# A change to a kernel

A Trainium2 kernel in Tile. Each change is traced through the code before it is run; then its result is given, and at the end why.

## The inputs

From the reference program:

~~~python
D_MODEL = 2048
BATCH = 1
SEQ = 512
DEPTH = 2
HEAD_DIM_A = 128
N_HEADS_A = D_MODEL // (2 * HEAD_DIM_A)
WIDTH_A = N_HEADS_A * HEAD_DIM_A
CONV_K = 5
CHUNK = 64
WIDTH_B = D_MODEL // 2
S5_GROUP_CH = 16
N_GROUPS_B = WIDTH_B // S5_GROUP_CH
S5_STATE = 64
DT_MIN = 0.001
DT_MAX = 0.1
RMS_EPS = 1e-6
COL_QKV = 3 * WIDTH_A
COL_ZA = WIDTH_A
COL_BETA = 2 * N_HEADS_A
COL_ALPHA = 2 * N_HEADS_A
COL_U = WIDTH_B
COL_ZB = WIDTH_B
COL_GATES = 2 * D_MODEL
PROJ_WIDTH = COL_QKV + COL_ZA + COL_BETA + COL_ALPHA + COL_U + COL_ZB + COL_GATES
SPLIT_POINTS = list(np.cumsum([COL_QKV, COL_ZA, COL_BETA, COL_ALPHA, COL_U, COL_ZB]).tolist())
kernel_name = "hybrid_gdn_s5_bidir_encoder"
~~~

The reference program's inputs, by name, type and shape:

~~~text
x: float32 [1, 512, 2048]
ln_g: float32 [2, 2048]
w_in: float32 [2, 2048, 10272]
conv_w: float32 [2, 5, 3072]
a_log: float32 [2, 2, 8]
dt_bias: float32 [2, 2, 8]
head_norm_g: float32 [2, 128]
lam_re: float32 [2, 2, 64, 64]
lam_im: float32 [2, 2, 64, 64]
log_dt: float32 [2, 2, 64]
b_re: float32 [2, 2, 64, 64, 16]
b_im: float32 [2, 2, 64, 64, 16]
c_re: float32 [2, 2, 64, 16, 64]
c_im: float32 [2, 2, 64, 16, 64]
d_skip: float32 [2, 1024]
w_glu: float32 [2, 1024, 1024]
b_glu: float32 [2, 1024]
w_pa: float32 [2, 1024, 2048]
w_pb: float32 [2, 1024, 2048]
b_gate: float32 [2, 4096]
w_out: float32 [2, 2048, 2048]
final_g: float32 [2048]
~~~

## The kernel

This version passes the check below. Parts that the changes do not touch are left out, as marked.

~~~python
from contextlib import ExitStack, nullcontext
import numpy as np
import concourse.bass as bass
import concourse.tile as tile
from concourse import mybir
from concourse._compat import with_exitstack
F32 = mybir.dt.float32
F32R = mybir.dt.float32r
I32 = mybir.dt.int32
AF = mybir.ActivationFunctionType
ALU = mybir.AluOpType
AX = mybir.AxisListType
PSUM = bass.MemoryType.PSUM
DRAM = bass.MemoryType.DRAM
D = 2048
SEQ = 512
DEPTH = 2
KT = D // 128
NH = 8
CH = 64
NCH = SEQ // CH
EPS = 1e-6
NG = 64
T_U, T_Q, T_K, T_V, T_ZA, T_ZB, T_GA, T_GB, N_CT = 0, 8, 16, 24, 32, 40, 48, 64, 80
MAGIC = 12582912.0
PRIO = 30000
XIN = 3
RAW = 2
CLB = 4
MB = 1
KFB = 1
N_Z0 = 46
YIN = 6
FILLS = (2, 3, 4)
X0 = 12
RGB = 2
WARM = 8
START_ENGINES = {mybir.EngineType.PE, mybir.EngineType.DVE, mybir.EngineType.Activation, mybir.EngineType.SP}
START = ("x0 h0 w0,0,4 s0 p0,1 x1 h1 p0,1 s1 w1,0,8 p1,2 x2 x3 h2 p0,1 p1,1 h3 p0,1 p1,1 s2 w0,4,4 "
# ... lines 40 to 44 left out
def _bc(ap, shape):
    return ap.to_broadcast(shape)
def _split(nc, hi, lo, src):
    nc.scalar.copy(out=hi, in_=src)
    nc.vector.tensor_tensor(out=lo, in0=src, in1=hi.bitcast(F32), op=ALU.subtract)
def _rsqrt(nc, pool, out, a, tag, bufs=None):
    shape = list(a.shape)
    t = pool.tile(shape, F32, name="rt_" + tag, tag=tag, bufs=bufs)
    nc.scalar.activation(out=t, in_=a, func=AF.Sqrt)
    nc.vector.reciprocal(out=out, in_=t)
    nc.vector.tensor_tensor(out=t, in0=out, in1=out, op=ALU.mult)
    nc.vector.tensor_tensor(out=t, in0=t, in1=a, op=ALU.mult)
    nc.vector.tensor_scalar(out=t, in0=t, scalar1=-0.5, scalar2=1.5, op0=ALU.mult, op1=ALU.add)
    nc.vector.tensor_tensor(out=out, in0=out, in1=t, op=ALU.mult)
def _dense(c, w, nk, hi, lo):
    gen = _dense_steps(c, w, nk, hi, lo)
    while True:
        try:
            next(gen)
        except StopIteration as e:
            return e.value
def _weights(c, w):
    n = w.shape[1]
    with c.tc.high_priority(offset=PRIO):
        raw = c.stage.tile([128, 8, 128], F32, name="w_raw", tag="w_raw", bufs=RAW)[:, 0:n]
        c.nc.sync.dma_start(out=raw, in_=w)
        wh = c.stage.tile([128, 8, 128], F32R, name="w_hi", tag="w_hi")[:, 0:n]
        wl = c.stage.tile([128, 8, 128], F32R, name="w_lo", tag="w_lo")[:, 0:n]
        _split(c.nc, wh, wl, raw)
    return wh, wl
class _Fill:
    def __init__(self, gen):
        self.gen = gen
    def run(self, n=None):
        while n is None or n > 0:
            if next(self.gen, self) is self:
                return
            n = n and n - 1
def _steps(c, acc, nk, unit, hi, lo):
    k = 0
    while k < nk:
        wh, wl = unit(k)
        for q in range(wh.shape[1]):
            c.nc.tensor.matmul(acc, wh[:, q, :], lo(k), start=k == 0, stop=False)
            c.nc.tensor.matmul(acc, wh[:, q, :], hi(k), start=False, stop=False)
            c.nc.tensor.matmul(acc, wl[:, q, :], hi(k), start=False, stop=k == nk - 1)
            k += 1
            yield
def _dense_steps(c, w, nk, hi, lo, unit=None, pool=None):
    acc = (pool or c.psd).tile([128, SEQ], F32, name="acc", tag="acc")
    yield from _steps(c, acc, nk, unit or (lambda k: _weights(c, w[:, k:k + 8, :])), hi, lo)
    return acc
def _sum_sq(c, ps, acc, t0, n, first):
    for t in range(n):
        c.nc.tensor.matmul(ps[:, t:t + 1], acc[:, (t0 + t) * 128:(t0 + t + 1) * 128], c.ones,
                           start=first and t == 0, stop=True, skip_group_check=True)
def _rsqrt_mean(c, ps, n):
    a = c.tmp.tile([128, 4], F32, name="ss_a", tag="ss_a")[:, 0:n]
    c.nc.vector.tensor_scalar(out=a, in0=ps, scalar1=1.0 / D, scalar2=EPS, op0=ALU.mult, op1=ALU.add)
    r = c.tmp.tile([128, 4], F32, name="ss_r", tag="ss_r")[:, 0:n]
    c.nc.gpsimd.tensor_tensor(out=r, in0=a, in1=_bc(c.mhalf, [128, n]), op=ALU.pow)
    return r
def _spread(c, pb, r, n):
    for t in range(n):
        c.nc.tensor.matmul(pb[:, t * 128:(t + 1) * 128], _bc(r[:, t:t + 1], [128, 128]), c.ident, start=True, stop=True)
def _rstd(c, acc, out):
    ps = c.psq.tile([128, 4], F32, name="ps_ss", tag="psq")
    _sum_sq(c, ps, acc, 0, 4, True)
    r = _rsqrt_mean(c, ps, 4)
    pb = c.psq.tile([128, SEQ], F32, name="ps_sb", tag="psq")
    _spread(c, pb, r, 4)
    c.nc.scalar.copy(out=out, in_=pb)
def _scaled_parts(c, x, g, hi, lo):
    c.nc.scalar.activation(out=hi, in_=x, func=AF.Copy, scale=g)
    c.nc.vector.scalar_tensor_tensor(out=lo, in0=x, scalar=g, in1=hi.bitcast(F32), op0=ALU.mult, op1=ALU.subtract)
def _add_squares(c, pool, k, x, acc):
    if k == 0:
        c.nc.scalar.activation(out=acc, in_=x, func=AF.Square)
    else:
        sq = pool.tile([128, SEQ], F32, name="sq", tag="t1")
        c.nc.scalar.activation(out=sq, in_=x, func=AF.Square)
        c.nc.vector.tensor_tensor(out=acc, in0=acc, in1=sq, op=ALU.add)
def _gates(c, w, hi, lo):
    nc = c.nc
    acc = c.psd.tile([128, SEQ], F32, name="acc", tag="acc")[0:64]
    with c.tc.high_priority(offset=PRIO):
        raw = c.stage.tile([128, KT, 32], F32, name="w_raw", tag="w_raw", bufs=RAW)
        nc.sync.dma_start(out=raw, in_=w)
        ws = c.stage.tile([128, KT, 64], F32R, name="w_hi", tag="w_hi")
# ... lines 134 to 137 left out
    with c.tc.high_priority(offset=PRIO):
        s = c.tmp.tile([128, SEQ], F32, name="ba", tag="t2")[0:64]
        nc.vector.tensor_tensor(out=s, in0=acc, in1=c.rstd[0:64], op=ALU.mult)
        ba = c.psq.tile([128, SEQ], F32, name="ps_ba", tag="psq")
        nc.tensor.matmul(ba, c.sum2, s, start=True, stop=True)
    return ba
def _rows(c, l, ba):
    nc = c.nc
    i = c.i
    with c.tc.tile_pool(name=f"rows{l}", bufs=1, side="right", reuse_waits="tile") as rp:
        A, B = slice(64, 128), slice(0, 64)
        par = rp.tile([128, 2], F32, name="dt_par")
        chmask = rp.tile([128, SEQ], F32, name="chmask")
        c.q.dma_start(out=chmask, in_=i["chmask"])
        c.q.dma_start(out=par, in_=i["dt_par"][l])
        beta = rp.tile([64, SEQ], F32, name="beta")
        nc.scalar.activation(out=beta, in_=ba[B], func=AF.Sigmoid)
        for d in range(2):
            c.q.dma_start(out=c.d_beta[l][d], in_=beta[32 * d:32 * d + 8, :])
        nega = rp.tile([128, 1], F32, name="nega")
        nc.scalar.activation(out=nega[A], in_=par[A, 1:2], func=AF.Exp)
        nc.vector.tensor_scalar(out=nega[A], in0=nega[A], scalar1=-1.0, scalar2=None, op0=ALU.mult)
        x = rp.tile([128, SEQ], F32, name="sp_x")
        nc.vector.tensor_scalar(out=x[A], in0=ba[A], scalar1=par[A, 0:1], scalar2=None, op0=ALU.add)
        e = rp.tile([128, SEQ], F32, name="sp_e")
        nc.scalar.activation(out=e[A], in_=x[A], func=AF.Abs)
        nc.scalar.activation(out=e[A], in_=e[A], func=AF.Exp, scale=-1.0)
        s = rp.tile([128, SEQ], F32, name="sp_s")
        nc.vector.tensor_scalar(out=s[A], in0=e[A], scalar1=2.0, scalar2=None, op0=ALU.add)
        nc.vector.reciprocal(out=s[A], in_=s[A])
        nc.vector.tensor_tensor(out=s[A], in0=s[A], in1=e[A], op=ALU.mult)
        s2 = e
        nc.vector.tensor_tensor(out=s2[A], in0=s[A], in1=s[A], op=ALU.mult)
        p = rp.tile([128, SEQ], F32, name="sp_p")
        nc.vector.tensor_scalar(out=p[A], in0=s2[A], scalar1=2.0 / 17, scalar2=None, op0=ALU.mult)
        for m in (15, 13, 11, 9, 7, 5, 3):
            nc.vector.scalar_tensor_tensor(out=p[A], in0=p[A], scalar=2.0 / m, in1=s2[A], op0=ALU.add, op1=ALU.mult)
        nc.vector.scalar_tensor_tensor(out=p[A], in0=p[A], scalar=2.0, in1=s[A], op0=ALU.add, op1=ALU.mult)
        nc.vector.scalar_tensor_tensor(out=p[A], in0=x[A], scalar=0.0, in1=p[A], op0=ALU.max, op1=ALU.add)
        R = rp.tile([128, SEQ], F32, name="r_tr")
        nc.vector.tensor_scalar(out=R[A], in0=p[A], scalar1=nega[A], scalar2=None, op0=ALU.mult)
        gc = x
        nc.vector.tensor_tensor_scan(out=gc[64:96, :], data0=chmask[64:96, :], data1=R[64:96, :], initial=0.0,
                                     op0=ALU.mult, op1=ALU.add)
        nc.vector.tensor_tensor_scan(out=gc[96:128, ::-1], data0=chmask[96:128, :], data1=R[96:128, ::-1],
                                     initial=0.0, op0=ALU.mult, op1=ALU.add)
        eg = s
        nc.scalar.activation(out=eg[A], in_=gc[A], func=AF.Exp)
        nc.scalar.copy(out=c.egr[B], in_=eg[A])
        nc.vector.tensor_tensor(out=c.egr[A], in0=eg[A], in1=c.egr[B].bitcast(F32), op=ALU.subtract)
        gv = gc.rearrange("p (n c) -> p n c", c=CH)
        dv = e.rearrange("p (n c) -> p n c", c=CH)
        for lo_, at in ((64, CH - 1), (96, 0)):
            S = slice(lo_, lo_ + 32)
            nc.vector.tensor_tensor(out=dv[S], in0=_bc(gv[S, :, at:at + 1], [32, NCH, CH]), in1=gv[S], op=ALU.subtract)
        nc.scalar.activation(out=R[B], in_=e[A], func=AF.Exp)
        ps = c.psq.tile([128, SEQ], F32, name="ps_rt", tag="psq")
        for t in range(4):
            nc.tensor.transpose(ps[:, t * 128:(t + 1) * 128], R[:, t * 128:(t + 1) * 128], c.ident)
        nc.vector.tensor_copy(out=c.gtok.rearrange("p t r -> p (t r)"), in_=ps)
        g = c.gtok[:, :, 64:128].rearrange("p t (d r) -> p t d r", d=2)[:, :, :, 0:8]
        gp = [c.gpart[:, q].rearrange("p t (d r) -> p t d r", d=2) for q in range(2)]
        for d in range(2):
            nc.scalar.copy(out=c.gph[:, :, d], in_=g[:, :, d])
            nc.vector.tensor_copy(out=gp[0][:, :, d], in_=c.gph[:, :, d].bitcast(F32))
            nc.vector.tensor_tensor(out=gp[1][:, :, d], in0=g[:, :, d], in1=gp[0][:, :, d], op=ALU.subtract)
def _halves(c, out, w, x, start, stop):
    for r in (slice(0, 64), slice(64, 128)):
        c.nc.tensor.matmul(out[r], w[:, r], x, start=start, stop=stop)
def _exp_poly(nc, pool, out, x, tag):
    shape = list(x.shape)
    n = pool.tile(shape, F32, name=f"ex_n{tag}", tag="ex_n")
    r = pool.tile(shape, F32, name=f"ex_r{tag}", tag="ex_r")
    p = pool.tile(shape, F32, name=f"ex_p{tag}", tag="ex_p")
    V = nc.vector
# ... lines 213 to 225 left out
def _sincos(nc, pool, s_out, c_out, x, tag):
    shape = list(x.shape)
    V = nc.vector
    mk = lambda nm: pool.tile(shape, F32, name=f"{nm}{tag}", tag=nm)
# ... lines 230 to 247 left out
    cq, sq = n, r2
# ... lines 249 to 260 left out
def _s5_tables(c, l):
    nc, tc, i = c.nc, c.tc, c.i
    V = nc.vector
    LOH, HIH = slice(0, 64), slice(64, 128)
    with tc.tile_pool(name=f"s5t_{l}", bufs=1, reuse_waits="tile") as pp, \
            tc.tile_pool(name=f"pst_{l}", bufs=1, space=PSUM, reuse_waits="tile") as pst:
        lam = pp.tile([128, 3, 64], F32, name="lam_in")
        b_in = pp.tile([128, 2, 128, 16], F32, name="b_in")
# ... lines 269 to 272 left out
        mk = lambda nm: pp.tile([128, 64], F32, name=nm)
        re, im, ld = lam[:, 0], lam[:, 1], lam[:, 2]
        dt, t0, t1, mag = mk("p_dt"), mk("p_t0"), mk("p_t1"), mk("p_mag")
        w = pp.tile([128, 4, 2, 64], F32, name="p_w")
# ... lines 277 to 300 left out
        ps = pst.tile([128, 4, 128], F32, name="ps_w")
        for k in range(4):
            nc.tensor.transpose(ps[:, k], w[:, k].rearrange("g r p -> g (r p)"), c.ident)
        lr = pp.tile([128, 9, 128], F32, name="lam_r")
        lq = pp.tile([128, 9, 128], F32, name="lam_q")
        f = pp.tile([128, 2, 128], F32, name="p_f")
        V.memset(lr[:, 0], 1.0)
        V.memset(lq[:, 0], 0.0)
        nc.scalar.copy(out=lr[:, 1], in_=ps[:, 0])
        nc.scalar.copy(out=lq[:, 1], in_=ps[:, 1])
        nc.scalar.copy(out=f, in_=ps[:, 2:4])
        p0 = pp.tile([128, 4, 128], F32, name="p_w0")
        p1 = pp.tile([128, 4, 128], F32, name="p_w1")
# ... lines 314 to 323 left out
        te = pp.tile([128, 2, 8, 128], F32, name="lam_e")
        to = pp.tile([128, 2, 9, 128], F32, name="lam_o")
        l8 = pp.tile([128, 3, 2, 2, NG], F32, name="lam_8")
# ... lines 327 to 351 left out
def _s5(ctx, c, l):
    nc, tc, i = c.nc, c.tc, c.i
    V = nc.vector
    HG = NG // 2
    _s5_tables(c, l)
    pss = ctx.enter_context(tc.tile_pool(name=f"pss{l}", bufs=3, space=PSUM, reuse_waits="tile"))
    LOH, HIH = slice(0, 64), slice(64, 128)
    for hf in range(2):
        with ExitStack() as es:
            sp = es.enter_context(tc.tile_pool(name=f"s5_{l}_{hf}", bufs=1, reuse_waits="tile"))
            H = sp.tile([128, 2, HG, 65], F32, name="h_st")
            lo_ = sp.tile([128, 2, 9, 64], F32, name="lam_o")
            bp = sp.tile([128, 65, 16], F32, name="b_bar")
            l8 = sp.tile([128, 3, 2, 2, HG], F32, name="lam_8")
            es2 = ExitStack()
            wk = es2.enter_context(tc.tile_pool(name=f"s5e_{l}_{hf}", bufs=2, reuse_waits="tile"))
            le = wk.tile([128, 2, 8, 64], F32, name="lam_e", bufs=1)
            bs = wk.tile([128, 64, 16], F32, name="b_swap", bufs=1)
# ... lines 370 to 379 left out
            def gen(out, a, b, lam, cs, kn):
                W = [128, 8, kn, 16]
                t = wk.tile([128, 8, 9, 16], F32, name="g_t", tag="g_t", bufs=1)[:, :, 0:kn, :]
                p, q = [lam[:, z, :, cs].rearrange("p k g -> p g k").unsqueeze(3) for z in range(2)]
                V.tensor_tensor(out=out, in0=_bc(a.unsqueeze(2), W), in1=_bc(p, W), op=ALU.mult)
                V.tensor_tensor(out=t, in0=_bc(b.unsqueeze(2), W), in1=_bc(q, W), op=ALU.mult)
                V.tensor_tensor(out=out, in0=out, in1=t, op=ALU.add)
            def load_u(j):
                u = wk.tile([128, 8, 64], F32, name="u_ch", tag="u_ch")
                c.q.dma_start(out=u.rearrange("p g n -> p (g n)"),
                              in_=c.d_u[l][j].rearrange("s (c g) n -> (s c) (g n)", g=8))
                return u
            h0 = H[:, 0, 0, 0:1]
            for q in range(8):
# ... lines 394 to 397 left out
                E = wk.tile([128, 8, 8, 16], F32, name="e_m", tag="e_m")
                gen(E, bp[:, cs], bs[:, cs], le, cs, 8)
                et = wk.tile([128, 2, 4, 128], F32, name="e_t", tag="e_t")
                pt = [pss.tile([128, 4, 128], F32, name="ps_et", tag="ps") for _ in range(2)]
# ... lines 402 to 406 left out
                pe = pss.tile([128, 2, 4, 64], F32, name="ps_e", tag="ps")
# ... lines 408 to 414 left out
            wk = es.enter_context(tc.tile_pool(name=f"s5o_{l}_{hf}", bufs=2, reuse_waits="tile"))
            def advance(out, x, lam, a, b):
                lr_, li_ = lam
                V.tensor_tensor(out=a, in0=lr_, in1=x, op=ALU.mult)
                V.tensor_tensor(out=b[LOH], in0=li_[HIH], in1=x[HIH], op=ALU.mult)
                V.tensor_tensor(out=b[HIH], in0=li_[LOH], in1=x[LOH], op=ALU.mult)
                V.tensor_tensor(out=a, in0=a, in1=b, op=ALU.add)
                V.tensor_tensor(out=out, in0=out, in1=a, op=ALU.add)
            def both(n):
                base = H[:, 0, 0, n:n + 1]
                return bass.AP(tensor=base.tensor, offset=base.offset,
                               ap=[list(base.ap[0]), [HG * 65 + 64 - 2 * n, 2], [65, HG]])
            def many(first, k, step, count):
                m = {8: 0, 16: 1}[k]
                for d in range(2):
                    for g0 in range(0, HG, 16):
                        gs = slice(g0, g0 + 16)
                        at = lambda n: H[:, d, gs, n:n + (count - 1) * step + 1:step] if d == 0 else \
                            H[:, d, gs, 64 - n - (count - 1) * step:65 - n:step]
                        t = wk.tile([128, 2, 576], F32, name="st_m", tag="g_t", bufs=1)
                        W = [128, 16, count]
                        a, b = [t[:, z, 0:16 * count].rearrange("p (g n) -> p g n", g=16) for z in range(2)]
                        advance(at(first), at(first - k // 8), [_bc(l8[:, m, z, d, gs].unsqueeze(2), W) for z in range(2)], a, b)
            many(2, 8, 2, 31)
            many(4, 16, 4, 15)
            for n in range(4, 60, 4):
                t = wk.tile([128, 2, 2, HG], F32, name="st_t", tag="g_t", bufs=1)
# ... lines 442 to 445 left out
            def kernels(jl):
                j = hf * 4 + jl
                u = load_u(j)
                ci = wk.tile([128, 2, 2, 8, 16], F32, name="c_in", tag="c_in", bufs=1)
                c.q.dma_start(out=ci, in_=i["s5_c"][l, j])
                nc.scalar.mul(out=ci[HIH], in_=ci[HIH], mul=-1.0)
                kf = wk.tile([128, 2, 15, 16], F32, name="k_f", tag="k_f", bufs=KFB)
                V.tensor_tensor(out=kf[:, :, 7], in0=_bc(c.eye16.unsqueeze(1), [128, 2, 16]),
                                in1=_bc(c.dsk[:, j * 2:j * 2 + 2].unsqueeze(2), [128, 2, 16]), op=ALU.mult)
                C = []
                pk = pss.tile([128, 2, 2, 8, 16], F32, name="ps_k", tag="ps")
                for q in range(2):
                    cs = slice(jl * 16 + q * 8, jl * 16 + q * 8 + 8)
                    cm = wk.tile([128, 8, 9, 16], F32, name=f"c_l{q}", tag="c_l", bufs=CLB)
                    gen(cm, ci[:, 0, q], ci[:, 1, q], lo_, cs, 9)
                    C.append(cm)
                    for d in range(2):
                        for g in range(4):
                            at = cs.start + 4 * d + g
                            nc.tensor.matmul(pk[32 * g:32 * g + 32, d, q], bp[:, at:at + 2].rearrange("p g c -> p (g c)"),
                                             cm[:, 4 * d + g, d:d + 8, :], start=True, stop=True)
                nc.scalar.copy(out=kf[:, :, 8:15], in_=pk[:, 0, :, 1:8])
                nc.scalar.copy(out=kf[:, :, 0:7], in_=pk[:, 1, :, 0:7])
                V.tensor_tensor(out=kf[:, :, 7], in0=kf[:, :, 7], in1=pk[:, 0, :, 0], op=ALU.add)
                V.tensor_tensor(out=kf[:, :, 7], in0=kf[:, :, 7], in1=pk[:, 1, :, 7], op=ALU.add)
                c.q.dma_start(out=c.d_k[l][j].rearrange("q g c k -> (g c) q k"), in_=kf.rearrange("p q k c -> p q (k c)"))
                M = wk.tile([128, 8, 8, 16], F32, name="m_l", tag="m_l", bufs=MB)
                for s_ in range(8):
                    c.q.dma_start(out=M[s_ * 16:(s_ + 1) * 16].rearrange("p g t c -> p g (t c)"),
                                  in_=c.d_k[l][j][:, :, 0:16, (7 - s_) * 16:(15 - s_) * 16].rearrange("q g c k -> c (q g) k"))
                return u, C, M
            def outputs(jl, u, C, M):
                j = hf * 4 + jl
                py = pss.tile([128, 8, 64], F32, name="ps_y", tag="ps")
                for g in range(8):
                    gg, q, gq = jl * 8 + g, g // 4, g % 4
                    _halves(c, py[:, g, :], C[q][:, gq, 1:9, :].rearrange("p t c -> p (t c)"), H[:, 0, gg, 0:64], True, False)
                    _halves(c, py[:, g, :], C[q][:, 4 + gq, 0:8, :].rearrange("p t c -> p (t c)"), H[:, 1, gg, 1:65], False, False)
                    _halves(c, py[:, g, :], M[:, g].rearrange("p t c -> p (t c)"), u[:, g, :], False, True)
                ys = wk.tile([128, 8, 64], F32, name="y_s", tag="y_s", bufs=1)
                nc.scalar.activation(out=ys, in_=py, func=AF.Gelu_apprx_tanh)
                c.q.dma_start(out=c.d_y[l][j].rearrange("t c g n -> (t c) (g n)"), in_=ys.rearrange("p g n -> p (g n)"))
            ready = [kernels(0)]
            for jl in range(4):
                if jl < 3:
                    ready.append(kernels(jl + 1))
                outputs(jl, *ready[jl])
def _conv_silu(c, acc, cw):
    nc = c.nc
    pre = c.tmp.tile([128, SEQ], F32, name="cv_pre", tag="t0")
    nc.vector.tensor_tensor(out=pre, in0=acc, in1=c.rstd, op=ALU.mult)
    y = c.tmp.tile([128, SEQ], F32, name="cv_y", tag="t1")
    nc.scalar.activation(out=y, in_=pre, func=AF.Copy, scale=cw[:, 2:3])
    for tap, (o0, o1, i0) in {0: (2, 512, 0), 1: (1, 512, 0), 3: (0, 511, 1), 4: (0, 510, 2)}.items():
        nc.vector.scalar_tensor_tensor(out=y[:, o0:o1], in0=pre[:, i0:i0 + o1 - o0], scalar=cw[:, tap:tap + 1],
                                       in1=y[:, o0:o1], op0=ALU.mult, op1=ALU.add)
    nc.scalar.activation(out=pre, in_=y, func=AF.Silu)
    return pre
def _qk_norms(c, ss):
    nc = c.nc
    sr = c.tmp.tile([128, 128], F32, name="qk_s", tag="qk_s", bufs=1)
    nc.vector.tensor_copy(out=sr, in_=ss)
    ps = c.psq.tile([128, 4, 32], F32, name="ps_qt", tag="psq")
    nc.tensor.transpose(ps.rearrange("p t r -> p (t r)"), sr, c.ident)
    a = c.tmp.tile([128, 4, 16], F32, name="qk_a", tag="qk_a", bufs=1)
    nc.vector.tensor_scalar(out=a, in0=ps[:, :, 0:16], scalar1=EPS, scalar2=None, op0=ALU.add)
    rs = c.tmp.tile([128, 4, 16], F32, name="qk_rs", tag="qk_rs", bufs=1)
    _rsqrt(nc, c.tmp, rs, a, "qk_t", bufs=1)
    nc.vector.tensor_scalar(out=c.rq, in0=rs[:, :, 8:16], scalar1=128.0 ** -0.5, scalar2=None, op0=ALU.mult)
    pt = c.psq.tile([8, SEQ], F32, name="ps_rk", tag="psq")
    for t in range(4):
        nc.tensor.transpose(pt[:, t * 128:(t + 1) * 128], rs[:, t, 0:8], c.ident)
    nc.scalar.copy(out=c.rsr[0:8], in_=pt)
    nc.vector.tensor_tensor(out=c.rsr[64:72], in0=pt, in1=c.rsr[0:8].bitcast(F32), op=ALU.subtract)
def _qkv(c, l, hi, lo):
    nc, tc = c.nc, c.tc
    w = c.i["w_in"]
    ss = c.psq.tile([128, 128], F32, name="ps_qk", tag="psq")
    order = [(kind, h) for h in range(NH) for kind in (1, 0)] + [(2, h) for h in range(NH)]
    for kind, h in order:
        if (kind, h) == (2, 0):
            _qk_norms(c, ss)
        ct = (T_Q, T_K, T_V)[kind] + h
        acc = _dense(c, w[l, ct], KT, hi, lo)
        with tc.high_priority(offset=3 * PRIO):
            y = _conv_silu(c, acc, c.cw[:, kind * 8 + h, :])
            if kind == 2:
                pt = c.psq.tile([128, 4, 128], F32, name="ps_v", tag="psq")
                for t in range(4):
                    nc.tensor.transpose(pt[:, t, :], y[:, t * 128:(t + 1) * 128], c.ident)
                vt = c.tmp.tile([128, 4, 128], F32, name="v_t", tag="t1")
                nc.scalar.copy(out=vt, in_=pt)
                c.q.dma_start(out=c.d_v[l][:, :, h, :].rearrange("t p d -> p t d"), in_=vt)
            else:
                row = h if kind == 1 else 8 + h
                c.q.dma_start(out=c.d_qk[l][h, :, 1 - kind, :], in_=y)
                sq = c.tmp.tile([128, SEQ], F32, name="qk_sq", tag="t2")
                nc.scalar.activation(out=sq, in_=y, func=AF.Square)
                for t in range(4):
                    nc.tensor.matmul(ss[32 * t:32 * t + 32], c.onecol[:, 31 - row:63 - row], sq[:, t * 128:(t + 1) * 128],
                                     start=(kind, h) == order[0], stop=(kind, h) == order[15], skip_group_check=True)
def _delta_pre(c, l):
    nc, tc = c.nc, c.tc
    V = nc.vector
    W = [128, 2, 4, CH]
    W4 = [128, 4, CH]
    with tc.tile_pool(name=f"dp_{l}", bufs=1, side="right", reuse_waits="tile") as wk, \
            tc.tile_pool(name=f"pp_{l}", bufs=1, space=PSUM, side="right", reuse_waits="tile") as pp:
        def store(out, x):
            if h % 4 < 2:
                c.q.dma_start(out=out, in_=x)
            else:
                c.q.dma_start(out=out[64:128], in_=x[0:64])
                c.q.dma_start(out=out[0:64], in_=x[64:128])
        for h in range(NH):
            ps = c.psq.tile(W, F32, name="ps_d", tag="psq")
            for d in range(2):
                tri = (c.mask_f, c.mask_b)[d]
                for q in range(2):
                    rg = wk.tile(W4, F32R, name="r_g", tag="r_g", bufs=RGB)
                    V.tensor_tensor(out=rg, in0=_bc(tri.unsqueeze(1), W4), in1=_bc(c.gpart[:, q, :, 8 * d + h:8 * d + h + 1], W4), op=ALU.mult)
                    nc.tensor.matmul(ps[:, d], c.strict[d], rg, start=q == 0, stop=q == 1)
            ev = wk.tile(W, F32, name="e_v", tag="o_t", bufs=2)
# ... lines 569 to 572 left out
            kq = wk.tile([128, 2, SEQ], F32, name="k_q")
            c.q.dma_start(out=kq, in_=c.d_qk[l][h])
            pb = c.psq.tile([128, SEQ], F32, name="ps_b", tag="psq")
            nc.tensor.matmul(pb, _bc(c.selr[:, h:h + 1], [128, 128]), c.rsr, start=True, stop=True)
            V.tensor_tensor(out=kq[:, 0, :], in0=kq[:, 0, :], in1=pb, op=ALU.mult)
            for d in range(2):
                pe = c.psq.tile([128, SEQ], F32, name="ps_eg", tag="psq")
                r = 32 * d + h
                nc.tensor.matmul(pe, _bc(c.selr[:, r:r + 1], [128, 128]), c.egr, start=True, stop=True)
                ke = wk.tile([128, 4, 4, CH], F32, name="k_e")
                pv = pe.rearrange("p (t a c) -> p t a c", t=4, a=2)
                kv = kq.rearrange("p z (t a c) -> p z t a c", t=4, a=2)
                V.tensor_tensor(out=ke[:, :, 0:4:3, :], in0=kv[:, 1], in1=pv, op=ALU.mult)
                V.tensor_tensor(out=ke[:, :, 1:3, :], in0=kv[:, 0], in1=pv, op=ALU.mult)
                last = CH - 1 if d == 0 else 0
                nc.scalar.copy(out=c.egl[:, h // 4, d if h % 4 < 2 else 1 - d, h % 4, ::1 - 2 * d], in_=pe[:, last:SEQ:CH])
                c.q.dma_start(out=c.d_keqe[l][d, :, :, h, :].rearrange("n p x -> p n x"),
                              in_=ke.rearrange("p t (a z) c -> p (t a) (z c)", a=2))
            pg = pp.tile([128, 4, 2, CH], F32, name="ps_g", tag="pp")
# ... lines 592 to 595 left out
            lt = wk.tile(W, F32, name="l_t", tag="o_t", bufs=2)
# ... lines 597 to 602 left out
            pk = pp.tile([128, 4, 128], F32, name="ps_kt", tag="pp")
            for t in range(4):
                nc.tensor.transpose(pk[:, t, :], kq[:, 0, t * 128:(t + 1) * 128], c.ident)
            for d in range(2):
                kd = wk.tile([128, 4, 128], F32, name="k_d", tag="o_t", bufs=2)
# ... lines 608 to 610 left out
def _delta_inv(c, l):
    nc, tc = c.nc, c.tc
    V = nc.vector
    with tc.tile_pool(name=f"di_{l}", bufs=1, reuse_waits="tile") as pp:
        li = pp.tile([128, CH, CH], F32, name="l_in")
        c.q.dma_start(out=li, in_=c.d_lt[l].rearrange("d h (n s) c -> (d h n) s c", s=CH))
        be = pp.tile([128, CH], F32, name="beta_i")
        c.q.dma_start(out=be, in_=c.d_beta[l].rearrange("d h (n s) -> (d h n) s", s=CH))
        nb = pp.tile([128, CH], F32, name="nbeta_i")
        V.tensor_scalar(out=nb, in0=be, scalar1=-1.0, scalar2=None, op0=ALU.mult)
        X = pp.tile([128, CH, CH], F32, name="x_inv")
        W = [64, 16, CH]
        F, B = slice(0, 64), slice(64, 128)
        for q in range(0, CH, 16):
            r = slice(q, q + 16)
            V.tensor_tensor(out=X[F, r], in0=li[F].rearrange("p s c -> p c s")[:, r], in1=_bc(nb[F, r].unsqueeze(2), W), op=ALU.mult)
            V.tensor_tensor(out=X[B, r], in0=li[B, r], in1=_bc(nb[B].unsqueeze(1), W), op=ALU.mult)
        tm = pp.tile([128, 1024], F32, name="x_tmp")
        for k in range(1, CH - 1):
            n = CH - 1 - k
            t = tm[:, 0:n * k].rearrange("p (i j) -> p i j", j=k)
            V.tensor_tensor(out=t, in0=_bc(X[:, k + 1:, k:k + 1], [128, n, k]),
                            in1=_bc(X[:, k:k + 1, 0:k], [128, n, k]), op=ALU.mult)
            V.tensor_tensor(out=X[:, k + 1:, 0:k], in0=X[:, k + 1:, 0:k], in1=t, op=ALU.add)
        V.memset(X.rearrange("p i j -> p (i j)")[:, 0:CH * CH:CH + 1], 1.0)
        o = li
        for q in range(0, CH, 16):
            r = slice(q, q + 16)
            V.tensor_tensor(out=o[F, r], in0=X[F].rearrange("p c s -> p s c")[:, r], in1=_bc(be[F, r].unsqueeze(2), W), op=ALU.mult)
            V.tensor_tensor(out=o[B, r], in0=X[B, r], in1=_bc(be[B, r].unsqueeze(2), W), op=ALU.mult)
        c.q.dma_start(out=c.d_ti[l].rearrange("d h n s c -> (d h n) s c"), in_=o)
def _delta_scan(c, l, fill):
    nc, tc = c.nc, c.tc
    V = nc.vector
    HL = [slice(0, 64), slice(64, 128)]
    H4 = 4
    with ExitStack() as es:
        psp = es.enter_context(tc.tile_pool(name=f"sps_{l}", bufs=1, space=PSUM, reuse_waits="tile"))
        tp = es.enter_context(tc.tile_pool(name=f"st_{l}", bufs=1, side="right", reuse_waits="tile"))
        wk = es.enter_context(tc.tile_pool(name=f"sw_{l}", bufs=2, side="right", reuse_waits="tile"))
        Sg = [tp.tile([128, 2, H4, 128], F32, name=f"s_st{hg}") for hg in range(2)]
        og = [tp.tile([128, 4, H4, 128], F32, name=f"o_tok{hg}") for hg in range(2)]
        steps = [(hg, j) for hg in range(2) for j in range(NCH)]
        token = {}
        def where(j):
            n_ = (j, NCH - 1 - j)
            return n_, (n_[0] // 2, n_[1] // 2), (HL[j % 2], HL[1 - j % 2])
        def load(hg, j):
# ... lines 659 to 661 left out
            T = wk.tile([128, H4, CH], F32, name="t_i", tag="t_i")
            ke = []
            for d in range(2 if j else 0):
                x = wk.tile([128, 4, 128], F32, name=f"ke_s{d}", tag=f"ke_s{d}")
                c.q.dma_start(out=x, in_=c.d_keqe[l][d, n_[d], :, hs, :])
                ke.append(x)
            if p == 0:
                for d in range(2):
                    t = t_[d]
                    v = wk.tile([128, 4, 128], F32, name=f"v_s{d}", tag=f"v_s{d}")
                    c.q.dma_start(out=v, in_=c.d_v[l][t, :, hs, :])
                    kd = wk.tile([128, 4, 128], F32, name=f"kd_s{d}", tag=f"kd_s{d}")
                    c.q.dma_start(out=kd, in_=c.d_kd[l][d, t, :, hs, :])
                    A = wk.tile([128, 4, CH], F32, name=f"a_s{d}", tag=f"a_s{d}")
# ... lines 676 to 680 left out
        def norm(hg):
            ot = og[hg]
            ms = tp.tile([128, 4, H4], F32, name=f"o_ms{hg}")
            for t in range(4):
                sq = wk.tile([128, H4, 128], F32, name="o_sq", tag=f"o_sq{t % 2}", bufs=1)
# ... lines 686 to 688 left out
            f = tp.tile([128, 4, H4], F32, name=f"o_f{hg}")
# ... lines 690 to 697 left out
            def head(h):
                pt = c.psq.tile([128, 4, 128], F32, name="ps_o", tag="psq")
                for t in range(4):
                    nc.tensor.transpose(pt[:, t, :], ot[:, t, h, :], c.ident)
                of = wk.tile([128, 4, 128], F32, name="o_t", tag=f"o_sq{h % 2}", bufs=1)
                nc.vector.tensor_scalar(out=of, in0=pt, scalar1=c.hng, scalar2=None, op0=ALU.mult)
                c.q.dma_start(out=c.d_o[l][hg * 4 + h], in_=of.rearrange("p t x -> p (t x)"))
            return [lambda h=h: head(h) for h in range(H4)]
        def lanes(x, d):
            e = x[:, d, 0:1, 0:1]
            n = x.ap[1][0]
            return bass.AP(tensor=e.tensor, offset=e.offset,
                           ap=[list(x.ap[0]), [n * (1 - 2 * d) + 256, 2], [128, 2], [1, 128]])
        late = []
        ahead = load(*steps[0])
        for s, (hg, j) in enumerate(steps):
# ... lines 714 to 719 left out
            ps = psp.tile([128, 2, H4, 128], F32, name="ps_T", tag="T")
            r = wk.tile([128, H4, 128], F32, name="r_s", tag="r_s", bufs=1)
# ... lines 722 to 736 left out
            pv = psp.tile([128, 2, H4, 128], F32, name="ps_V", tag="W")
# ... lines 738 to 742 left out
            vv = wk.tile([128, 2, 2, 128], F32, name="v_n", tag="v_n")
            nc.scalar.copy(out=vv, in_=pv[:, :, 0:2, :])
            fill.run(FILLS[1])
            if j < NCH - 1:
                pS = psp.tile([128, 2, H4, 128], F32, name="ps_S", tag="W")
# ... lines 748 to 775 left out
def _start(c, tiles, x_in, g, hi, lo, ssq):
    nc, tc = c.nc, c.tc
    xs, units = {}, {}
    with ExitStack() as es:
        xp = es.enter_context(tc.tile_pool(name="x0", bufs=4, side="right", reuse_waits="tile"))
        pp = es.enter_context(tc.tile_pool(name="ps0", bufs=3, space=PSUM, reuse_waits="tile"))
        run = [_Fill(t(j, lambda k, j=j: units[j, k], pp)) for j, (t, _) in enumerate(tiles)]
        with tc.manual_schedule(engines=START_ENGINES):
            for op in START.split():
                a = [int(v) for v in op[1:].split(",")]
                k = a[0]
                if op[0] == "x":
                    xs[k] = xp.tile([128, SEQ], F32, name="x_in", tag="x_in", bufs=X0)
# ... lines 789 to 801 left out
def _finish(c, w, hi, lo, x, ssq, xf, fin, out):
    nc, tc = c.nc, c.tc
    V = nc.vector
    m, n = KT - 1, SEQ // 2
    HS = [slice(0, n), slice(n, SEQ)]
    units = [_weights(c, w[:, u:u + 8, :]) for u in range(0, KT, 8)]
    xr = c.tmp.tile([128, SEQ], F32, name="x_res", tag="x_in", bufs=XIN)
    nc.sync.dma_start(out=xr, in_=x)
    sq = c.tmp.tile([128, SEQ], F32, name="sq", tag="t1")
    with tc.tile_pool(name="fin", bufs=1, space=PSUM, reuse_waits="tile") as fp:
        ps = [fp.tile([128, 2], F32, name=f"f_ss{q}") for q in range(2)]
        pb = [fp.tile([128, n], F32, name=f"f_sb{q}") for q in range(2)]
        acc = [c.psd.tile([128, SEQ], F32, name="acc", tag="acc")[:, 0:n] for q in range(2)]
        def product(q):
            return _steps(c, acc[q], KT, lambda k: units[k // 8], lambda k: hi(k)[:, HS[q]], lambda k: lo(k)[:, HS[q]])
        def residual(q):
            V.tensor_tensor(out=xr[:, HS[q]], in0=xr[:, HS[q]], in1=acc[q], op=ALU.add)
            nc.scalar.activation(out=sq[:, HS[q]], in_=xr[:, HS[q]], func=AF.Square)
            nc.scalar.activation(out=xf[m // 8][:, m % 8, HS[q]], in_=xr[:, HS[q]], func=AF.Copy, scale=fin[:, m:m + 1])
        def scaled(q):
            for k in range(KT // 2, 0, -1):
                z = xf[(k - 1) // 4][:, (k - 1) % 4 * 2:(k - 1) % 4 * 2 + 2, HS[q]]
                V.tensor_tensor(out=z, in0=z, in1=_bc(pb[q].unsqueeze(1), [128, 2, n]), op=ALU.mult)
                nc.sync.dma_start(out=out[2 * k - 2:2 * k, :, HS[q]].rearrange("m p n -> p m n"), in_=z)
                yield
# ... lines 827 to 850 left out
def hybrid_encoder_kernel(ctx: ExitStack, tc: tile.TileContext, i: dict, out: bass.AP, dbg=None):
# ... lines 852 to 855 left out
    V = nc.vector
    const = ctx.enter_context(tc.tile_pool(name="const", bufs=1))
    c.one = ctx.enter_context(tc.tile_pool(name="one", bufs=1))
    c.stage = ctx.enter_context(tc.tile_pool(name="stage", bufs=3))
    c.tmp = ctx.enter_context(tc.tile_pool(name="tmp", bufs=2))
    P = ctx.enter_context(tc.tile_pool(name="acts", bufs=1))
    c.psd = ctx.enter_context(tc.tile_pool(name="psd", bufs=3, space=PSUM))
    c.psq = ctx.enter_context(tc.tile_pool(name="psq", bufs=1, space=PSUM))
    c.dram = ctx.enter_context(tc.tile_pool(name="scratch", bufs=1, space=DRAM))
    dt = lambda nm, shape: [c.dram.tile(shape, F32, name=f"{nm}{l}") for l in range(DEPTH)]
# ... lines 866 to 874 left out
    c.d_v = dt("d_v", [4, 128, NH, 128])
# ... lines 876 to 886 left out
    def load(nm, shape, pool=const):
        t = pool.tile(shape, F32, name="k_" + nm, tag="t2" if pool is c.tmp else "k_" + nm)
        c.q.dma_start(out=t, in_=i[nm])
        return t
    def ptile(q):
        return P.tile([128, 8, SEQ], F32R, name=f"act{q}", tag=f"act{q}")
    one = const.tile([128, 1], F32, name="one")
    nc.vector.memset(one, 1.0)
    nc.scalar.activation(out=one, in_=one, func=AF.Square)
    c.rsr = const.tile([128, SEQ], F32R, name="rsr")
    nc.vector.memset(c.rsr.bitcast(F32), 0.0)
    warm = c.psq.tile([128, SEQ], F32, name="warm", tag="psq")
    for _ in range(WARM):
        nc.tensor.matmul(warm, c.rsr[:, 0:128], c.rsr, start=True, stop=True)
    lng = [const.tile([128, KT], F32, name=f"lng{l}") for l in range(DEPTH)]
# ... lines 902 to 904 left out
    hi = lambda k: xg[k // 8][:, k % 8, :]
    lo = lambda k: xg[2 + k // 8][:, k % 8, :]
    ssq = c.one.tile([128, SEQ], F32, name="ssq", tag="ssq")
    c.ones = const.tile([128, 1], F32, name="ones")
    nc.vector.memset(c.ones, 1.0)
    c.onecol = const.tile([128, 64], F32, name="onecol")
    nc.vector.memset(c.onecol, 0.0)
    nc.vector.memset(c.onecol[:, 31:32], 1.0)
    c.mhalf = const.tile([128, 1], F32, name="mhalf")
    nc.vector.memset(c.mhalf, -0.5)
    c.ident = load("ident", [128, 128])
# ... lines 916 to 918 left out
    for nm in ("str_f", "str_b"):
        t = load(nm, [128, 128], c.tmp)
        c.strict.append(const.tile([128, 128], F32R, name="r_" + nm))
        nc.vector.tensor_copy(out=c.strict[-1], in_=t)
    c.eye16 = load("eye16", [128, 16])
    c.sum2 = load("sum2", [64, 128])
    sel = load("sel", [128, 64], c.tmp)
    c.selr = const.tile([128, 64], F32R, name="selr")
    nc.vector.tensor_copy(out=c.selr, in_=sel)
    fin = load("final_g", [128, KT])
    c.egr = const.tile([128, SEQ], F32R, name="egr")
    c.rstd = const.tile([128, SEQ], F32, name="rstd_b")
    c.gtok = const.tile([128, 4, 128], F32, name="gtok")
    c.gph = const.tile([128, 4, 2, 8], F32R, name="gph")
    c.gpart = const.tile([128, 2, 4, 16], F32, name="gpart")
    c.egl = const.tile([128, 2, 2, 4, NCH], F32, name="egl")
    c.rq = const.tile([128, 4, NH], F32, name="rq")
    for l in range(DEPTH):
        w = i["w_in"]
        def u_tile(j, unit=None, pool=None):
            acc = yield from _dense_steps(c, w[l, T_U + j], KT, hi, lo, unit, pool)
            with tc.high_priority(offset=PRIO):
                u = c.tmp.tile([128, 8, 64], F32, name="u_t", tag="t0")
                V.tensor_tensor(out=u, in0=acc.rearrange("p (n s) -> p s n", s=8),
                                in1=c.rstd.rearrange("p (n s) -> p s n", s=8), op=ALU.mult)
                c.q.dma_start(out=c.d_u[l][j].rearrange("s p n -> p s n"), in_=u)
        n_u = 0
        if l == 0:
            _start(c, [(u_tile, w[l, T_U + j]) for j in range(3)], i["x"], lng[0], hi, lo, ssq)
            n_u = 3
        else:
            _rstd(c, ssq, c.rstd)
        par = c.one.tile([128, 24 * 5], F32, name="cw")
        nc.sync.dma_start(out=par, in_=i["conv_w"][l])
        c.cw = par.rearrange("p (t k) -> p t k", k=5)
        chp = c.one.tile([128, 41], F32, name="chp")
        nc.sync.dma_start(out=chp, in_=i["ch_par"][l])
        bglu, bgate, c.hng = chp[:, 0:8], chp[:, 8:40], chp[:, 40:41]
        c.dsk = c.one.tile([128, 16], F32, name="dsk")
        nc.sync.dma_start(out=c.dsk, in_=i["d_skip"][l])
        for j in range(n_u, 8):
            _Fill(u_tile(j)).run()
        ba = _gates(c, i["w_ba"][l], hi, lo)
        _rows(c, l, ba)
        with tc.high_priority(offset=2 * PRIO):
            _s5(c, l)
        _qkv(c, l, hi, lo)
        _delta_pre(c, l)
        _delta_inv(c, l)
        def z_tile(j):
            acc = yield from _dense_steps(c, w[l, T_ZA + j], KT, hi, lo)
            with tc.high_priority(offset=PRIO):
                z = c.tmp.tile([128, SEQ], F32, name="z_t", tag="t0")
                V.tensor_tensor(out=z, in0=acc, in1=c.rstd, op=ALU.mult)
                if j < 16:
                    nc.scalar.activation(out=z, in_=z, func=AF.Silu)
                    nc.sync.dma_start(out=(c.d_za if j < 8 else c.d_zb)[l][j % 8], in_=z)
                else:
                    nc.scalar.activation(out=z, in_=z, func=AF.Sigmoid, bias=bgate[:, j - 16:j - 15])
                    nc.sync.dma_start(out=c.d_g[l][j - 16], in_=z)
        ys = []
        def load_y(pool, tag, bufs, q, j):
            y = pool.tile([128, SEQ], F32, name="ys_in", tag=tag, bufs=bufs)
            q.dma_start(out=y.rearrange("p (t n) -> p t n", t=8), in_=c.d_y[l][j].rearrange("t c g n -> (c g) t n"))
            return y
        def state_branch():
            yh, bh, yl, bl = [ptile(q) for q in range(4)]
            for j in range(8):
                y = ys[j] if j < YIN else load_y(c.tmp, "x_in", XIN, nc.sync, j)
                with tc.high_priority(offset=PRIO):
                    _split(nc, yh[:, j, :], yl[:, j, :], y)
            for j in range(8):
                acc = yield from _dense_steps(c, i["w_glu"][l, j], 8, lambda k: yh[:, k, :], lambda k: yl[:, k, :])
                with tc.high_priority(offset=PRIO):
                    y = c.tmp.tile([128, 8, 64], F32, name="ys_in", tag="x_in", bufs=XIN)
                    nc.sync.dma_start(out=y, in_=c.d_y[l][j].rearrange("t c g n -> (c g) t n"))
                    z = c.tmp.tile([128, SEQ], F32, name="z_in", tag="t2")
                    nc.sync.dma_start(out=z, in_=c.d_zb[l][j])
                    s = c.tmp.tile([128, SEQ], F32, name="glu_s", tag="t0")
                    nc.scalar.activation(out=s, in_=acc, func=AF.Sigmoid, bias=bglu[:, j:j + 1])
                    V.tensor_tensor(out=s, in0=s, in1=y.rearrange("p t n -> p (t n)"), op=ALU.mult)
                    V.tensor_tensor(out=z.rearrange("p (n t) -> p t n", t=8), in0=z.rearrange("p (n t) -> p t n", t=8),
                                    in1=s.rearrange("p (t n) -> p t n", t=8), op=ALU.mult)
                    _split(nc, bh[:, j, :], bl[:, j, :], z)
            for m in range(KT):
                acc = yield from _dense_steps(c, i["w_pb"][l, m], 8, lambda k: bh[:, k, :], lambda k: bl[:, k, :])
                with tc.high_priority(offset=PRIO):
                    gb = c.tmp.tile([128, SEQ], F32, name="g_in2", tag="t2")
                    nc.sync.dma_start(out=gb, in_=c.d_g[l][16 + m])
                    V.tensor_tensor(out=gb, in0=acc, in1=gb, op=ALU.mult)
                    nc.sync.dma_start(out=c.d_m[l][m], in_=gb)
        def filler():
            ys.extend(load_y(yp, "ys", YIN, c.q, j) for j in range(YIN))
            for j in range(N_Z0, 48):
                yield from z_tile(j)
            yield from state_branch()
        for j in range(N_Z0):
            _Fill(z_tile(j)).run()
        with tc.tile_pool(name=f"yin_{l}", bufs=1, reuse_waits="tile") as yp, \
# ... lines 1018 to 1021 left out
        with tc.tile_pool(name=f"end_{l}", bufs=1, reuse_waits="tile") as ep:
            mh = [ep.tile([128, 8, SEQ], F32R, name=f"m_h{q}") for q in range(2)]
            ml = [ep.tile([128, 8, SEQ], F32R, name=f"m_l{q}") for q in range(2)]
            ah, al = ptile(0), ptile(2)
            with tc.tile_pool(name=f"ain_{l}", bufs=3, side="right", reuse_waits="tile") as ip:
                for h in range(8):
                    o = ip.tile([128, SEQ], F32, name="o_in", tag="o_in")
                    nc.sync.dma_start(out=o, in_=c.d_o[l][h])
                    z = ip.tile([128, SEQ], F32, name="z_in", tag="z_in")
                    nc.sync.dma_start(out=z, in_=c.d_za[l][h])
                    with tc.high_priority(offset=PRIO):
                        V.tensor_tensor(out=o, in0=o, in1=z, op=ALU.mult)
                        _split(nc, ah[:, h, :], al[:, h, :], o)
            for m in range(KT):
                acc = _dense(c, i["w_pa"][l, m], 8, lambda k: ah[:, k, :], lambda k: al[:, k, :])
                with tc.high_priority(offset=PRIO):
                    ga = c.tmp.tile([128, SEQ], F32, name="g_in", tag="t2")
                    nc.sync.dma_start(out=ga, in_=c.d_g[l][m])
                    gb = c.tmp.tile([128, SEQ], F32, name="m_in", tag="x_in", bufs=XIN)
# ... lines 1041 to 1045 left out
            if not last:
                xg = [ptile(q) for q in range(4)]
            else:
                xf = [ptile(q).bitcast(F32) for q in range(2)]
            ssq = c.one.tile([128, SEQ], F32, name="ssq", tag="ssq")
            mhi = lambda k: mh[k // 8][:, k % 8, :]
            mlo = lambda k: ml[k // 8][:, k % 8, :]
            for m in range(KT - last):
                acc = _dense(c, i["w_out"][l, m], KT, mhi, mlo)
                with tc.high_priority(offset=PRIO):
                    xr = c.tmp.tile([128, SEQ], F32, name="x_res", tag="x_in", bufs=XIN)
                    nc.sync.dma_start(out=xr, in_=(i["x"] if l == 0 else d_x[l - 1])[m])
                    V.tensor_tensor(out=xr, in0=xr, in1=acc, op=ALU.add)
                    if not last:
                        nc.sync.dma_start(out=d_x[l][m], in_=xr)
                        _scaled_parts(c, xr, lng[l + 1][:, m:m + 1], xg[m // 8][:, m % 8, :], xg[2 + m // 8][:, m % 8, :])
                        _add_squares(c, c.tmp, m, xr, ssq)
                    else:
                        sq = ssq if m == 0 else c.tmp.tile([128, SEQ], F32, name="sq", tag="t1")
# ... lines 1065 to 1072 left out
def _layout(inp):
    f = {k: np.asarray(v) for k, v in inp.items()}
    A = np.ascontiguousarray
    L = DEPTH
    o = {}
    def tiles(w):
        l, k, n = w.shape
        return w.reshape(l, k // 128, 128, n // 128, 128).transpose(0, 3, 2, 1, 4)
# ... lines 1081 to 1134 left out
    o["eye16"] = np.tile(np.eye(32, 16, dtype=np.float32), (4, 1))
# ... lines 1136 to 1143 left out
def kernel(**inputs):
# ... lines 1145 to 1148 left out
    ins = {k[3:-5]: nc.dram_tensor(k, v.shape, mybir.dt.from_np(v.dtype), kind="ExternalInput").ap()
           for k, v in arrays.items()}
    out = nc.dram_tensor("out_0_dram", (KT, 128, SEQ), F32, kind="ExternalOutput").ap()
# ... lines 1152 to 1157 left out
~~~

## The check

Each version is built for the chip and then run in the instruction-level simulator with its race detector on. The run must end, and the outputs must be finite and agree with the reference within bounds. A version can fail by a data race, a semaphore race, a deadlock, NaN or inf, wrong values, a read of memory that it has not written, or a refusal by the build. The simulator fills memory that was never written with NaN and refuses most reads of bytes that still belong to an earlier tile. Tile gives a tile its slot at its first write; tiles of one tag take their slots in the order in which the code first writes them, while other ready work may be reordered; a deadlock over slots is found when the kernel is built.

## Change 1, to the kernel above

~~~diff
--- before.py
+++ after.py
@@ -505,6 +505,7 @@
     nc = c.nc
     sr = c.tmp.tile([128, 128], F32, name="qk_s", tag="qk_s", bufs=1)
     nc.vector.tensor_copy(out=sr, in_=ss)
+    yield
     ps = c.psq.tile([128, 4, 32], F32, name="ps_qt", tag="psq")
     nc.tensor.transpose(ps.rearrange("p t r -> p (t r)"), sr, c.ident)
     a = c.tmp.tile([128, 4, 16], F32, name="qk_a", tag="qk_a", bufs=1)
@@ -512,6 +513,7 @@
     rs = c.tmp.tile([128, 4, 16], F32, name="qk_rs", tag="qk_rs", bufs=1)
     _rsqrt(nc, c.tmp, rs, a, "qk_t", bufs=1)
     nc.vector.tensor_scalar(out=c.rq, in0=rs[:, :, 8:16], scalar1=128.0 ** -0.5, scalar2=None, op0=ALU.mult)
+    yield
     pt = c.psq.tile([8, SEQ], F32, name="ps_rk", tag="psq")
     for t in range(4):
         nc.tensor.transpose(pt[:, t * 128:(t + 1) * 128], rs[:, t, 0:8], c.ident)
@@ -522,28 +524,43 @@
     w = c.i["w_in"]
     ss = c.psq.tile([128, 128], F32, name="ps_qk", tag="psq")
     order = [(kind, h) for h in range(NH) for kind in (1, 0)] + [(2, h) for h in range(NH)]
+    squares, values = [], []
+    norms = None
+    def sums(kind, h, sq):
+        row = h if kind == 1 else 8 + h
+        for t in range(4):
+            nc.tensor.matmul(ss[32 * t:32 * t + 32], c.onecol[:, 31 - row:63 - row], sq[:, t * 128:(t + 1) * 128],
+                             start=(kind, h) == order[0], stop=(kind, h) == order[15], skip_group_check=True)
+    def tokens(h, y):
+        pt = c.psq.tile([128, 4, 128], F32, name="ps_v", tag="psq")
+        for t in range(4):
+            nc.tensor.transpose(pt[:, t, :], y[:, t * 128:(t + 1) * 128], c.ident)
+        with tc.high_priority(offset=3 * PRIO):
+            vt = c.tmp.tile([128, 4, 128], F32, name="v_t", tag="t1")
+            nc.scalar.copy(out=vt, in_=pt)
+            c.q.dma_start(out=c.d_v[l][:, :, h, :].rearrange("t p d -> p t d"), in_=vt)
     for kind, h in order:
-        if (kind, h) == (2, 0):
-            _qk_norms(c, ss)
         ct = (T_Q, T_K, T_V)[kind] + h
         acc = _dense(c, w[l, ct], KT, hi, lo)
+        if len(squares) == 2:
+            for a in squares:
+                sums(*a)
+            squares = []
+        if values:
+            tokens(*values.pop())
+        if kind == 2:
+            norms = norms or _qk_norms(c, ss)
+            next(norms, None)
         with tc.high_priority(offset=3 * PRIO):
             y = _conv_silu(c, acc, c.cw[:, kind * 8 + h, :])
             if kind == 2:
-                pt = c.psq.tile([128, 4, 128], F32, name="ps_v", tag="psq")
-                for t in range(4):
-                    nc.tensor.transpose(pt[:, t, :], y[:, t * 128:(t + 1) * 128], c.ident)
-                vt = c.tmp.tile([128, 4, 128], F32, name="v_t", tag="t1")
-                nc.scalar.copy(out=vt, in_=pt)
-                c.q.dma_start(out=c.d_v[l][:, :, h, :].rearrange("t p d -> p t d"), in_=vt)
+                values.append((h, y))
             else:
-                row = h if kind == 1 else 8 + h
                 c.q.dma_start(out=c.d_qk[l][h, :, 1 - kind, :], in_=y)
                 sq = c.tmp.tile([128, SEQ], F32, name="qk_sq", tag="t2")
                 nc.scalar.activation(out=sq, in_=y, func=AF.Square)
-                for t in range(4):
-                    nc.tensor.matmul(ss[32 * t:32 * t + 32], c.onecol[:, 31 - row:63 - row], sq[:, t * 128:(t + 1) * 128],
-                                     start=(kind, h) == order[0], stop=(kind, h) == order[15], skip_group_check=True)
+                squares.append((kind, h, sq))
+    return lambda: tokens(*values.pop())
 def _delta_pre(c, l):
     nc, tc = c.nc, c.tc
     V = nc.vector
@@ -962,7 +979,7 @@
         _rows(c, l, ba)
         with tc.high_priority(offset=2 * PRIO):
             _s5(c, l)
-        _qkv(c, l, hi, lo)
+        last_v = _qkv(c, l, hi, lo)
         _delta_pre(c, l)
         _delta_inv(c, l)
         def z_tile(j):
~~~

### Trace

1. The diff, hunk by hunk.
   - `_qk_norms` gains two `yield` lines, one after `sr` is copied from `ss` and one after `c.rq`. It becomes a three-part generator. It touches tags `psq`, `qk_s`, `qk_a`, `qk_rs` and `qk_t`.
   - `_qkv` gains the lists `squares` and `values`, the variable `norms`, and the helpers `sums` (matmuls into `ss`) and `tokens` (transposes into `ps_v`, copy to `v_t`, DMA to `c.d_v[l][:, :, h, :]`).
   - The loop now runs `sums` in pairs, `tokens` one head late, and one `next(norms, None)` per value tile. The inline transposes and matmuls are removed.
   - `_qkv` now returns `lambda: tokens(*values.pop())`.
   - The kernel body now has `last_v = _qkv(c, l, hi, lo)`.

2. The loop over `order` has 24 trips: trips 0 to 15 alternate kind 1 and 0, and trips 16 to 23 are kind 2 with h = 0 to 7. Trips 0 and 1 append to `squares`. At trip 2, after `_dense`, the length is 2, so both go through `sums` and the list empties. A middle trip, 8, flushes the entries of trips 6 and 7. Trip 16 flushes 14 and 15, so all sixteen rows are summed.

3. Do the `sq` tiles outlive their slots? Tag `t2` in `c.tmp` has 2 buffers. At trip 2 the matmuls reading squares 0 and 1 are written in code before the third `qk_sq` tile. The third tile waits on reads already in the program and on nothing later, so there is no cycle.

4. Do the `start` flags still fit? `order[0]` is (1, 0), and its four matmuls with `start=True` each write a different 32-partition quadrant, `ss[32 * t:32 * t + 32]`. The Trainium skill (PSUM) states that such a start clears the bits of the bank only in the quadrants written. Every later matmul writes the whole 32-row window of its quadrant with `start=False` and adds to it. Overlapping writes keep their code order through the tracked dependencies even though `sums` has lost its raised priority. The last entry, `order[15]` = (0, 7), carries `stop`. The sums are unchanged.

5. Could slot order on `psq` lock up? The pool has `bufs=1`. `ss` is first written at trip 2 and last read by `nc.vector.tensor_copy(out=sr, in_=ss)`, reached by the first `next` at trip 16, after the flush. At trip 16 `values` is empty, so no `ps_v` comes before that copy. The order on the tag is then `ps_qk`; at trip 17 `ps_v` of head 0 and `ps_qt`; at trip 18 `ps_v` of head 1 and `ps_rk`; and then one `ps_v` per trip. Each is read out before the next tile in code. `_dense` uses `psd`, a separate pool. No wait points forward.

6. Does the generator finish? The first `next` stops after `sr`, the second (trip 17) after `c.rq`, and the third (trip 18) runs through the writes of `c.rsr[0:8]` and `c.rsr[64:72]` and ends. From trip 19 on, `norms` is a generator object and true, so `norms or _qk_norms(c, ss)` makes no new one, and `next(norms, None)` returns None. `c.rq` and `c.rsr` are complete before `_delta_pre` is traced. The tiles `sr` and `rs` carried over the yields have tags nothing else in the printed code takes.

7. The value tile `y` is `pre`, tag `t0`, with 2 buffers. At trip 17 the transposes of `y` of head 0 come in code before that trip's `cv_pre`. For `t1`, the order is `cv_y` (trip 16), `v_t` of head 0, `cv_y` (trip 17), `v_t` of head 1; each is consumed before a slot two places later needs it. No stall. The operands are those of the old code: TensorE reads SBUF fp32 and writes PSUM, and ScalarE reads PSUM.

8. Which heads reach `tokens`? Trip 16 appends (0, y). Trip 17 pops head 0 and appends head 1. A middle trip, 20, pops head 3 and appends head 4. The last trip, 23, pops head 6 and appends (7, y). The loop then ends with head 7 still in `values`.

9. Is head 7 handled afterwards? Only the returned lambda would do it. The kernel binds it in `last_v = _qkv(c, l, hi, lo)`, and the next lines are `_delta_pre(c, l)` and `_delta_inv(c, l)`, with no `last_v()` among the printed lines. The name is introduced by this diff, and the left-out lines are outside its hunks, hence unchanged. In the passing version no such name existed for them to call, and neither `_delta_pre` nor `_delta_scan` is given it as an argument. So the call is never made, in either layer.

10. Who else writes `c.d_v[l][:, :, 7, :]`? `c.d_v = dt("d_v", [4, 128, NH, 128])` allocates one DRAM tile per layer. The only printed write is in `tokens`, formerly the inline DMA, and it covers heads 0 to 6. Head 7's 4 x 128 x 128 values are never stored.

11. Who reads them? In `_delta_scan`, `load` issues `c.q.dma_start(out=v, in_=c.d_v[l][t, :, hs, :])` into a tile `[128, 4, 128]`, so `hs` spans four heads. Its definition is in left-out lines, but the steps have `hg` = 0 and 1, and `norm` stores to `c.d_o[l][hg * 4 + h]`, so the second group stands for heads 4 to 7. Its first load includes head 7 and reads unwritten DRAM, which holds the simulator's NaN fill. Layer 0 already does this, on every schedule.

12. Is anything met earlier? Steps 3, 5 and 7 leave no deadlock, and step 6 no missing operand for `_delta_pre`. Ordering for heads 0 to 6 follows from tile dependencies. The added memory is nil.

13. Weighing: the one certain fault is the deferred head 7 that is never flushed. The read of never-written bytes of `d_v` comes first. Those bytes hold the NaN fill, so a report as NaN is the nearest alternative. The forecast is a failure by reading memory never written, in the first layer's scan of heads 4 to 7.

Verdict before the run: it reads memory that it has not written, or goes out of bounds (chance of passing: 3 in 100).

### Result

The version produced NaN or inf.

~~~text
NonfiniteError: d_v0_96 has 16384 nan elements, 25%
~~~

## Trying a fix

Steps 8 to 11 found it: `last_v` is never called. A load from `d_v0` spans four heads, 4 x 128 x 128 = 65536 elements; the 16384 NaN elements are 128 x 128, one head of four, 25%: head 7 in layer 0. The repair must store it.

~~~diff
--- before.py
+++ after.py
@@ -981,4 +981,5 @@
             _s5(c, l)
         last_v = _qkv(c, l, hi, lo)
+        last_v()
         _delta_pre(c, l)
         _delta_inv(c, l)
~~~

The call pops head 7 from `values`, so all eight heads are stored in each layer before the scan reads them. Placed before `_delta_pre`, it takes `psq` ahead of `ps_d` and ends the use of `y` before any `z_t` asks for tag `t0`, so no slot wait points forward. The deferral within the loop stays. The remaining risk is a fault in the reordered sums or norms that the NaN hid; steps 4 to 6 speak against one. Chance of passing: 94 in 100.

The patched version passed the check.

The run confirms that storing head 7 ends the NaN and that the reordered sums, norms and stores pass in both layers; the patched version was not run on a chip. The patch cures the fault. It gives up delaying head 7's transposes past a later product. Calling `last_v()` after the first `z_tile` would keep that delay. That the load takes four heads follows from its printed tile `[128, 4, 128]`; that head 7 is among them rests on the left-out definition of `hs`.

## Why change 1 failed

The deciding rule, that unwritten memory holds NaN, comes from the check's description; the missing store comes from the code. Before the change each value tile was transposed, copied and stored within its own trip, so the last head needed no later call. A chip would be harmed too: it would read whatever bytes the scratch held as head 7's values (not run).

The trace in hindsight. The cause was right, but the predicted kind of report was not. Steps 8 to 11 decided it.

Step 13 is false in "a failure by reading memory never written" as the kind of report: the run reported NaN, which the trace had only as "the nearest alternative".

Step 11 inferred from printed lines which heads the left-out `hs` selects; the reported 25% is one head in four and fits that. Step 9 inferred that the left-out lines hold no call, and the result agrees. The patched version's pass shows no deadlock in the deferred order of steps 3, 5 and 7.

To carry over. When a change defers each loop item's work to the next trip and returns a closure for the last item, find the call of that closure before the first reader of the deferred output.
